# Regrouped score banks in the dilated attention, split up-projection weight loads, and later placement of the norm-gain rows in the FFN down-projection

A Trainium2 kernel in Tile, reviewed for correctness before it was run.

## The reference

~~~python
import math
import jax, jax.numpy as jnp
from jax import lax
import numpy as np
D_MODEL = 1024
BATCH = 1
SEQ = 512
DEPTH = 2
HEAD_DIM = 64
ROPE_THETA = 500000.0
ROPE_DIM = HEAD_DIM // 4
NORM_EPS = 1e-6
Q_BLOCK = 128
A_PAIRS = ((128, 1), (512, 4), (2048, 16))
A_GROUPS = len(A_PAIRS)
A_HEADS = 4
A_OUT = A_HEADS * HEAD_DIM
B_HEADS = 4
B_OUT = B_HEADS * HEAD_DIM
IDX_HEADS = 8
IDX_DIM = 64
TOPK_MAX = 256
C_HEADS = 4
C_VDIM = 2 * HEAD_DIM
C_OUT = C_HEADS * C_VDIM
N_BRANCH = 3
A_IN = A_GROUPS * 3 * A_HEADS * HEAD_DIM
B_IN = 3 * B_HEADS * HEAD_DIM
IDX_IN = IDX_HEADS * IDX_DIM + IDX_DIM + IDX_HEADS
C_QK = C_HEADS * 2 * HEAD_DIM
C_IN = 2 * C_QK + C_OUT
GATE_IN = N_BRANCH * D_MODEL
IN_WIDTH = A_IN + B_IN + IDX_IN + C_IN + GATE_IN
IN_OFFSETS = [A_IN, A_IN + B_IN, A_IN + B_IN + IDX_IN, A_IN + B_IN + IDX_IN + C_IN]
D_FF = ((8 * D_MODEL // 3 + 127) // 128) * 128
CONV_WIDTH = 3
kernel_name = "hybrid_gated_dilated_dsa_diff_block"
def rms_norm(x, g):
    xf = x.astype(jnp.float32)
    y = xf * lax.rsqrt(jnp.mean(xf * xf, axis=-1, keepdims=True) + NORM_EPS)
    return (y * g.astype(jnp.float32)).astype(x.dtype)
def rope_tables(positions):
    inv = ROPE_THETA ** (-jnp.arange(0, ROPE_DIM, 2, dtype=jnp.float32) / ROPE_DIM)
    ang = positions.astype(jnp.float32)[..., None] * inv
    return jnp.cos(ang)[:, :, None, :], jnp.sin(ang)[:, :, None, :]
def apply_partial_rope(x, cos, sin):
    half = ROPE_DIM // 2
    x1 = x[..., :half].astype(jnp.float32)
    x2 = x[..., half:ROPE_DIM].astype(jnp.float32)
    rot = jnp.concatenate([x1 * cos - x2 * sin, x2 * cos + x1 * sin], axis=-1).astype(x.dtype)
    return jnp.concatenate([rot, x[..., ROPE_DIM:]], axis=-1)
def to_blocks(t):
    b, s = t.shape[:2]
    return jnp.moveaxis(t.reshape(b, s // Q_BLOCK, Q_BLOCK, *t.shape[2:]), 1, 0)
def from_blocks(t):
    t = jnp.moveaxis(t, 0, 1)
    return t.reshape(t.shape[0], t.shape[1] * t.shape[2], *t.shape[3:])
def banded_causal_attention(q, k, v, window):
    n, l, h, dh = q.shape
    nb = -(-l // Q_BLOCK)
    pad = nb * Q_BLOCK - l
    padf = lambda t: jnp.pad(t, ((0, 0), (0, pad), (0, 0), (0, 0))).reshape(n, nb, Q_BLOCK, h, dh)
    qb, kb, vb = padf(q), padf(k), padf(v)
    def with_prev(t):
        prev = jnp.pad(t[:, :-1], ((0, 0), (1, 0), (0, 0), (0, 0), (0, 0)))
        return jnp.concatenate([prev, t], axis=2)
    kk, vv = with_prev(kb), with_prev(vb)
    s = jnp.einsum('nbqhd,nbkhd->nbhqk', qb, kk).astype(jnp.float32) * (dh ** -0.5)
    qi = jnp.arange(Q_BLOCK)[:, None] + Q_BLOCK
    kj = jnp.arange(2 * Q_BLOCK)[None, :]
    dist = qi - kj
    band = (dist >= 0) & (dist <= window)
    inside = (jnp.arange(nb)[:, None] * Q_BLOCK - Q_BLOCK + kj) >= 0
    mask = band[None, :, :] & inside[:, None, :]
    s = jnp.where(mask[None, :, None], s, -jnp.inf)
    lse = jax.nn.logsumexp(s, axis=-1)
    p = jnp.exp(s - lse[..., None]).astype(v.dtype)
    o = jnp.einsum('nbhqk,nbkhd->nbqhd', p, vv).reshape(n, nb * Q_BLOCK, h, dh)[:, :l]
    lse = jnp.moveaxis(lse, 2, 3).reshape(n, nb * Q_BLOCK, h)[:, :l]
    return o, lse
def dilated_causal_attention(q, k, v, window, dilation):
    b, s, h, dh = q.shape
    m = s // dilation
    fold = lambda t: t.reshape(b, m, dilation, h, dh).transpose(0, 2, 1, 3, 4).reshape(b * dilation, m, h, dh)
    o, lse = banded_causal_attention(fold(q), fold(k), fold(v), window // dilation)
    o = o.reshape(b, dilation, m, h, dh).transpose(0, 2, 1, 3, 4).reshape(b, s, h, dh)
    lse = lse.reshape(b, dilation, m, h).transpose(0, 2, 1, 3).reshape(b, s, h)
    return o, lse
def mixer_dilated(qkv_a, cos, sin):
    b, s = qkv_a.shape[:2]
    outs, lses = [], []
    for g, (window, dilation) in enumerate(A_PAIRS):
        q = apply_partial_rope(qkv_a[:, :, g, 0], cos, sin)
        k = apply_partial_rope(qkv_a[:, :, g, 1], cos, sin)
        o, lse = dilated_causal_attention(q, k, qkv_a[:, :, g, 2], window, dilation)
        outs.append(o)
        lses.append(lse)
    alpha = jax.nn.softmax(jnp.stack(lses), axis=0).astype(qkv_a.dtype)
    o = jnp.einsum('gbsh,gbshd->bshd', alpha, jnp.stack(outs))
    return o.reshape(b, s, A_OUT)
def mixer_sparse(q, k, v, q_idx, k_idx, w_idx):
    b, s = q.shape[:2]
    topk = min(TOPK_MAX, s // 4)
    kpos = jnp.arange(s)
    starts = jnp.arange(s // Q_BLOCK) * Q_BLOCK
    def block(args):
        qb, qib, wb, start = args
        qpos = start + jnp.arange(Q_BLOCK)
        logits = jnp.einsum('bqhd,bsd->bqhs', qib, k_idx).astype(jnp.float32)
        score = jnp.einsum('bqhs,bqh->bqs', jax.nn.relu(logits), wb.astype(jnp.float32)) * (IDX_DIM ** -0.5)
        score = jnp.where(kpos[None, None, :] <= qpos[None, :, None], score, -jnp.inf)
        _, idx = lax.top_k(score, topk)
        k_sel = jax.vmap(lambda kk, ii: kk[ii])(k, idx)
        v_sel = jax.vmap(lambda vv, ii: vv[ii])(v, idx)
        att = jnp.einsum('bqhd,bqkhd->bhqk', qb, k_sel).astype(jnp.float32) * (HEAD_DIM ** -0.5)
        valid = idx <= qpos[None, :, None]
        att = jnp.where(valid[:, None], att, -jnp.inf)
        p = jax.nn.softmax(att, axis=-1).astype(v.dtype)
        return jnp.einsum('bhqk,bqkhd->bqhd', p, v_sel)
    o = lax.map(block, (to_blocks(q), to_blocks(q_idx), to_blocks(w_idx), starts))
    return from_blocks(o).reshape(b, s, B_OUT)
def mixer_diff(q, k, v, lam, lam_init, subln_g):
    b, s = q.shape[:2]
    kpos = jnp.arange(s)
    starts = jnp.arange(s // Q_BLOCK) * Q_BLOCK
    def block(args):
        qb, start = args
        qpos = start + jnp.arange(Q_BLOCK)
        sc = jnp.einsum('bqhcd,bkhcd->bhcqk', qb, k).astype(jnp.float32) * (HEAD_DIM ** -0.5)
        sc = jnp.where(kpos[None, :] <= qpos[:, None], sc, -jnp.inf)
        p = jax.nn.softmax(sc, axis=-1)
        a = (p[:, :, 0] - lam * p[:, :, 1]).astype(v.dtype)
        return jnp.einsum('bhqk,bkhe->bqhe', a, v)
    o = from_blocks(lax.map(block, (to_blocks(q), starts)))
    o = rms_norm(o, subln_g) * (1.0 - lam_init)
    return o.reshape(b, s, C_OUT)
def mixer_block(xn, cos, sin, w_in, w_br_a, w_br_b, w_br_c, w_out,
                lam_q1, lam_k1, lam_q2, lam_k2, lam_init, subln_g):
    b, s, _ = xn.shape
    proj = xn @ w_in
    pa, pb, pidx, pc, pg = jnp.split(proj, IN_OFFSETS, axis=-1)
    o_a = mixer_dilated(pa.reshape(b, s, A_GROUPS, 3, A_HEADS, HEAD_DIM), cos, sin)
    qkv_b = pb.reshape(b, s, 3, B_HEADS, HEAD_DIM)
    q_b = apply_partial_rope(qkv_b[:, :, 0], cos, sin)
    k_b = apply_partial_rope(qkv_b[:, :, 1], cos, sin)
    q_idx, k_idx, w_idx = jnp.split(pidx, [IDX_HEADS * IDX_DIM, IDX_HEADS * IDX_DIM + IDX_DIM], axis=-1)
    q_idx = apply_partial_rope(q_idx.reshape(b, s, IDX_HEADS, IDX_DIM), cos, sin)
    k_idx = apply_partial_rope(k_idx.reshape(b, s, 1, IDX_DIM), cos, sin)[:, :, 0]
    w_idx = w_idx * (IDX_HEADS ** -0.5)
    o_b = mixer_sparse(q_b, k_b, qkv_b[:, :, 2], q_idx, k_idx, w_idx)
    qc, kc, vc = jnp.split(pc, [C_QK, 2 * C_QK], axis=-1)
    qc = apply_partial_rope(qc.reshape(b, s, C_HEADS * 2, HEAD_DIM), cos, sin).reshape(b, s, C_HEADS, 2, HEAD_DIM)
    kc = apply_partial_rope(kc.reshape(b, s, C_HEADS * 2, HEAD_DIM), cos, sin).reshape(b, s, C_HEADS, 2, HEAD_DIM)
    vc = vc.reshape(b, s, C_HEADS, C_VDIM)
    f32 = jnp.float32
    lam = (jnp.exp(jnp.sum(lam_q1.astype(f32) * lam_k1.astype(f32)))
           - jnp.exp(jnp.sum(lam_q2.astype(f32) * lam_k2.astype(f32))) + lam_init)
    o_c = mixer_diff(qc, kc, vc, lam, lam_init, subln_g)
    gates = jax.nn.sigmoid(pg.reshape(b, s, N_BRANCH, D_MODEL))
    y = (gates[:, :, 0] * (o_a @ w_br_a) + gates[:, :, 1] * (o_b @ w_br_b)
         + gates[:, :, 2] * (o_c @ w_br_c))
    return y @ w_out
def conv_ffn(x, w_up, conv_w, conv_b, w_down):
    s = x.shape[1]
    h = x @ w_up
    hp = jnp.pad(h, ((0, 0), (CONV_WIDTH - 1, 0), (0, 0)))
    h = sum(hp[:, j:j + s] * conv_w[j] for j in range(CONV_WIDTH)) + conv_b
    g, u = jnp.split(h, 2, axis=-1)
    return (jax.nn.gelu(g, approximate=True) * u) @ w_down
def setup_inputs(seed: int = 0) -> dict:
    key = jax.random.key(seed)
    ks = jax.random.split(key, 24)
    f32 = jnp.float32
    dense = lambda k, shape, fan_in: jax.random.normal(k, shape, f32) * (fan_in ** -0.5)
    gain = lambda k, shape: 1.0 + 0.02 * jax.random.normal(k, shape, f32)
    return {
        "x": jax.random.normal(ks[0], (BATCH, SEQ, D_MODEL), f32),
        "positions": jnp.broadcast_to(jnp.arange(SEQ, dtype=jnp.int32), (BATCH, SEQ)),
        "w_in": dense(ks[1], (DEPTH, D_MODEL, IN_WIDTH), D_MODEL),
        "w_br_a": dense(ks[2], (DEPTH, A_OUT, D_MODEL), A_OUT),
        "w_br_b": dense(ks[3], (DEPTH, B_OUT, D_MODEL), B_OUT),
        "w_br_c": dense(ks[4], (DEPTH, C_OUT, D_MODEL), C_OUT),
        "w_out": dense(ks[5], (DEPTH, D_MODEL, D_MODEL), D_MODEL),
        "lam_q1": 0.1 * jax.random.normal(ks[6], (DEPTH, HEAD_DIM), f32),
        "lam_k1": 0.1 * jax.random.normal(ks[7], (DEPTH, HEAD_DIM), f32),
        "lam_q2": 0.1 * jax.random.normal(ks[8], (DEPTH, HEAD_DIM), f32),
        "lam_k2": 0.1 * jax.random.normal(ks[9], (DEPTH, HEAD_DIM), f32),
        "subln_g": gain(ks[10], (DEPTH, C_VDIM)),
        "norm_mix_pre": gain(ks[11], (DEPTH, D_MODEL)),
        "norm_mix_post": gain(ks[12], (DEPTH, D_MODEL)),
        "norm_ffn_pre": gain(ks[13], (DEPTH, D_MODEL)),
        "norm_ffn_post": gain(ks[14], (DEPTH, D_MODEL)),
        "w_ffn_up": dense(ks[15], (DEPTH, D_MODEL, 2 * D_FF), D_MODEL),
        "conv_w": dense(ks[16], (DEPTH, CONV_WIDTH, 2 * D_FF), CONV_WIDTH),
        "conv_b": 0.02 * jax.random.normal(ks[17], (DEPTH, 2 * D_FF), f32),
        "w_ffn_down": dense(ks[18], (DEPTH, D_FF, D_MODEL), D_FF),
    }
def reference(x, positions, w_in, w_br_a, w_br_b, w_br_c, w_out, lam_q1, lam_k1, lam_q2, lam_k2,
              subln_g, norm_mix_pre, norm_mix_post, norm_ffn_pre, norm_ffn_post,
              w_ffn_up, conv_w, conv_b, w_ffn_down):
    cos, sin = rope_tables(positions)
    for layer in range(DEPTH):
        lam_init = 0.8 - 0.6 * math.exp(-0.3 * layer)
        h = mixer_block(rms_norm(x, norm_mix_pre[layer]), cos, sin, w_in[layer], w_br_a[layer],
                        w_br_b[layer], w_br_c[layer], w_out[layer], lam_q1[layer], lam_k1[layer],
                        lam_q2[layer], lam_k2[layer], lam_init, subln_g[layer])
        x = x + rms_norm(h, norm_mix_post[layer])
        h = conv_ffn(rms_norm(x, norm_ffn_pre[layer]), w_ffn_up[layer], conv_w[layer],
                     conv_b[layer], w_ffn_down[layer])
        x = x + rms_norm(h, norm_ffn_post[layer])
    return x
_drawn_inputs = setup_inputs
def setup_inputs(seed=0):
    import zlib
    import numpy as np
    out = dict(_drawn_inputs(seed))
    spreads = {}
    factors = {'lam_q2': 2.692, 'norm_ffn_post': 2.939}
    for name, (base, spread) in spreads.items():
        noise = np.random.default_rng([zlib.crc32(name.encode()), seed]).standard_normal(out[name].shape)
        drawn = base * np.exp(spread * noise) if base else spread * noise
        out[name] = __import__('jax').numpy.asarray(drawn.astype(out[name].dtype))
    for name, factor in factors.items():
        out[name] = (out[name] * factor).astype(out[name].dtype)
    return out
~~~

## The kernel before

This version deadlocked:

~~~text
DeadlockException: Deadlock detected!
Tile u1515_8144 (needed by I-8430, InstTensorCopy from kernel.py::471) is waiting for a slot of tag 'u' of pool 'sb' (bufs=12); all of that tag's slots are held by u1293_6628, u1296_6641, u1307_6716, u1318_6791, u1329_6866, u1340_6941, u1351_7016, u1362_7091, u1373_7166, u1384_7241, u1513_8140, u1514_8142.
Tile mm1564_8502 (needed by I-8514, InstMatmult from kernel.py::144) is waiting for a slot of tag 'mm' of pool 'ps' (bufs=3); all of that tag's slots are held by mm1518_8147, mm1519_8148, mm1520_8149.
Tile wh1583_8656 (needed by I-8659, InstTensorCopy from kernel.py::123) is waiting for a slot of tag 'wh' of pool 'sb' (bufs=5); all of that tag's slots are held by wh1568_8506, wh1571_8536, wh1574_8566, wh1577_8596, wh1580_8626.
Tile wr1588_8715 (needed by I-8718, InstDMACopy from kernel.py::140) is waiting for a slot of tag 'wr' of pool 'sb' (bufs=2); all of that tag's slots are held by wr1582_8655, wr1585_8685.
If the tiles on a line above must be live at the same time, raise bufs= for their tag or give some of them another tag.
  line 685, in kernel: with _tile.TileContext(nc) as tc:
~~~

~~~python
import math
from contextlib import ExitStack
import concourse.bass as bass
import concourse.tile as tile
from concourse import mybir
from concourse.masks import make_identity
from concourse._compat import with_exitstack
F32 = mybir.dt.float32
F32R = mybir.dt.float32r
BF16 = mybir.dt.bfloat16
I32 = mybir.dt.int32
AF = mybir.ActivationFunctionType
ALU = mybir.AluOpType
AX = mybir.AxisListType
P = 128
S = 512
NT = S // P
D = 1024
KT = D // P
DEPTH = 2
HD = 64
DFF = 2816
NF = DFF // P
EPS = 1e-6
NEG = -1e30
MARK = -3e38
OFF_B = 2304
OFF_I = 3072
OFF_C = 3656
OFF_G = 5192
INV_FREQ = [1.0, 0.1939227432012558, 0.03760603070259094, 0.007292664609849453,
            0.0014142135623842478, 0.00027424818836152554, 5.3182957344688475e-05,
            1.0313385246263351e-05]
TWO_PI = [6.28125, 0.0019350051879882812, 3.019813448190689e-07]
TWO_PI_REST = 1.0253376273028358e-11
MAGIC = 12582912.0
@with_exitstack
def tile_trunk(ctx, tc, x, positions, w_in, w_br_a, w_br_b, w_br_c, w_out, lam_q1, lam_k1, lam_q2, lam_k2,
               subln_g, norm_mix_pre, norm_mix_post, norm_ffn_pre, norm_ffn_post,
               w_ffn_up, conv_w, conv_b, w_ffn_down, out):
    nc = tc.nc
    cp = ctx.enter_context(tc.tile_pool(name="cp", bufs=1))
    sb = ctx.enter_context(tc.tile_pool(name="sb", bufs=1))
    ps = ctx.enter_context(tc.tile_pool(name="ps", bufs=1, space=bass.MemoryType.PSUM))
    dr = ctx.enter_context(tc.tile_pool(name="dr", bufs=1, space=bass.MemoryType.DRAM))
    NBUF = dict(u=12, qk=4, v=4, wr=2, wh=5, wl=5, sm=4, pt=4, qr=2, th=2, s=24, s1=2, md=4, wi=1, lp=1, q0=2, cw=1)
    uid = [0]
    def alloc(shape, dtype, tag):
        uid[0] += 1
        return sb.tile(shape, dtype, tag=tag, name=f"{tag}{uid[0]}", bufs=NBUF[tag])
    def palloc(tag):
        uid[0] += 1
        return ps.tile([P, 512], F32, tag=tag, name=f"{tag}{uid[0]}",
                       bufs=dict(mm=3, sc=2, tp=2, pv=1)[tag])
    def small(n=8):
        return alloc([P, n], F32, "s")
    ident = cp.tile([P, P], F32, name="ident")
    make_identity(nc, ident)
    nhalf = cp.tile([P, 4], F32, name="nhalf")
    nc.gpsimd.memset(nhalf, -0.5)
    cmask = cp.tile([P, S], F32, name="cmask")
    nc.gpsimd.memset(cmask, 0.0)
    nc.gpsimd.affine_select(out=cmask[:, 384:512], in_=cmask[:, 384:512], compare_op=ALU.is_ge,
                            fill=NEG, base=0, pattern=[[-1, P]], channel_multiplier=1)
    mk = cp.tile([P, 384], F32, name="mk")
    m0, m12 = mk[:, 0:256], mk[:, 128:384]
    nc.gpsimd.memset(m0, 0.0)
    nc.gpsimd.affine_select(out=m0[:, 0:128], in_=m0[:, 0:128], compare_op=ALU.is_ge,
                            fill=NEG, base=0, pattern=[[1, P]], channel_multiplier=-1)
    nc.gpsimd.affine_select(out=m0[:, 128:256], in_=m0[:, 128:256], compare_op=ALU.is_ge,
                            fill=NEG, base=0, pattern=[[-1, P]], channel_multiplier=1)
    dist = alloc([P, P], I32, "sm")
    nc.gpsimd.iota(dist, pattern=[[-1, P]], base=512, channel_multiplier=1)
    nc.vector.tensor_scalar(dist, dist, 3, None, op0=ALU.bitwise_and)
    distf = alloc([P, P], F32, "sm")
    nc.vector.tensor_copy(distf, dist)
    nc.vector.tensor_scalar(distf, distf, 0.0, NEG, op0=ALU.is_gt, op1=ALU.mult)
    nc.vector.tensor_tensor(m12[:, 128:256], distf, m0[:, 128:256], op=ALU.min)
    pos_n = alloc([4, P], I32, "pt")
    nc.sync.dma_start(pos_n, positions[0].rearrange("(t p) -> t p", p=P))
    pos_p = alloc([P, 4], I32, "pt")
    nc.sync.dma_start(pos_p, positions[0].rearrange("(p r) -> p r", r=4))
    posf_n = alloc([4, P], F32, "pt")
    nc.vector.tensor_copy(posf_n, pos_n)
    posf = alloc([P, 8], F32, "pt")
    tpos = palloc("tp")
    nc.tensor.transpose(tpos[:, 0:4], posf_n, ident[0:4, 0:4])
    nc.vector.tensor_copy(posf[:, 0:4], tpos[:, 0:4])
    nc.vector.tensor_copy(posf[:, 4:8], pos_p)
    ang = alloc([P, 8, 8], F32, "th")
    for f in range(8):
        nc.vector.tensor_scalar(ang[:, :, f], posf, INV_FREQ[f], None, op0=ALU.mult)
    rn = alloc([P, 8, 8], F32, "sm")
    rh = alloc([P, 8, 8], F32, "sm")
    rl = alloc([P, 8, 8], F32, "sm")
    def round_(dst, src, mul):
        nc.vector.tensor_scalar(dst, src, mul, None, op0=ALU.mult)
        nc.vector.tensor_scalar(dst, dst, MAGIC, None, op0=ALU.add)
        nc.vector.tensor_scalar(dst, dst, -MAGIC, None, op0=ALU.add)
    round_(rn, ang, 1.0 / (2.0 * math.pi))
    round_(rh, rn, 1.0 / 4096.0)
    nc.vector.scalar_tensor_tensor(rl, rh, -4096.0, rn, op0=ALU.mult, op1=ALU.add)
    for c in TWO_PI:
        nc.vector.scalar_tensor_tensor(ang, rh, -4096.0 * c, ang, op0=ALU.mult, op1=ALU.add)
        nc.vector.scalar_tensor_tensor(ang, rl, -c, ang, op0=ALU.mult, op1=ALU.add)
    nc.vector.scalar_tensor_tensor(ang, rn, -TWO_PI_REST, ang, op0=ALU.mult, op1=ALU.add)
    nc.vector.tensor_scalar(ang, ang, 3.1415925, -3.1415925, op0=ALU.min, op1=ALU.max)
    cc = cp.tile([P, 8, 2, 8], F32, name="cc")
    sn = cp.tile([P, 8, 8], F32, name="sn")
    nsn = cp.tile([P, 8, 8], F32, name="nsn")
    nc.scalar.activation(sn, ang, AF.Sin)
    nc.vector.tensor_scalar(nsn, sn, -1.0, None, op0=ALU.mult)
    nc.vector.scalar_tensor_tensor(ang, ang, -1.0, ang, op0=ALU.mult, op1=ALU.max)
    nc.vector.tensor_scalar(ang, ang, -1.0, math.pi / 2.0, op0=ALU.mult, op1=ALU.add)
    nc.scalar.activation(cc[:, :, 0, :], ang, AF.Sin)
    nc.vector.tensor_copy(cc[:, :, 1, :], cc[:, :, 0, :])
    xh = cp.tile([P, KT, S], F32R, name="xh")
    xl = cp.tile([P, KT, S], F32R, name="xl")
    xdr = [x[0]] + [dr.tile([S, D], F32, name=f"xd{i}") for i in range(3)] + [out[0]]
    a_scr = [[dr.tile([S, 132], F32, name=f"ascr{l}_{p}") for p in range(2)] for l in range(DEPTH)]
    def split(hi, lo, src, scale=None):
        if scale is None:
            nc.scalar.copy(hi, src)
            nc.vector.tensor_tensor(lo, src, hi.bitcast(F32), op=ALU.subtract)
        else:
            nc.scalar.activation(hi, src, AF.Copy, scale=scale)
            nc.vector.scalar_tensor_tensor(lo, src, scale, hi.bitcast(F32), op0=ALU.mult, op1=ALU.subtract)
    def load_w(shape, srcs):
        n = 1
        for v in shape:
            n *= v
        raw = alloc([P, 1024], F32, "wr")
        hi = alloc([P, 1024], F32R, "wh")
        lo = alloc([P, 1024], F32R, "wl")
        names = " ".join(f"a{i}" for i in range(len(shape)))
        kw = {f"a{i}": v for i, v in enumerate(shape)}
        view = lambda t: t[:, 0:n].rearrange(f"p ({names}) -> p {names}", **kw)
        rv = view(raw)
        for dst, src in srcs(rv):
            nc.sync.dma_start(dst, src)
        split(hi[:, 0:n], lo[:, 0:n], raw[:, 0:n])
        return view(hi), view(lo)
    def mm3(dst, a, b, start, stop):
        nc.tensor.matmul(dst, a[0], b[0], start=start, stop=False)
        nc.tensor.matmul(dst, a[0], b[1], start=False, stop=False)
        nc.tensor.matmul(dst, a[1], b[0], start=False, stop=stop)
    def rstd_from(ms, n=1):
        r = small()
        nc.gpsimd.tensor_tensor(r[:, 0:n], ms, nhalf[:, 0:n], op=ALU.pow)
        return r[:, 0:n]
    def bcast_row(src):
        g = alloc([P, D], F32, "u")
        nc.sync.dma_start(g, src.to_broadcast([P, D]))
        return g
    def pre_norm(xt, t, g, dst):
        junk = alloc([P, D], BF16, "sm")
        ss = small()
        nc.scalar.activation(junk, xt, AF.Square, accum_out=ss[:, 0:1])
        ms = small()
        nc.vector.tensor_scalar(ms[:, 0:1], ss[:, 0:1], 1.0 / D, EPS, op0=ALU.mult, op1=ALU.add)
        r = rstd_from(ms[:, 0:1])
        nc.vector.scalar_tensor_tensor(dst, xt, r, g, op0=ALU.mult, op1=ALU.mult)
        for j in range(2):
            tp = palloc("tp")
            for i in range(4):
                k = 4 * j + i
                nc.tensor.transpose(tp[:, i * P:(i + 1) * P], dst[:, k * P:(k + 1) * P], ident)
            tv = tp.rearrange("p (k c) -> p k c", k=4)
            split(xh[:, 4 * j:4 * j + 4, t * P:(t + 1) * P], xl[:, 4 * j:4 * j + 4, t * P:(t + 1) * P], tv)
    def rope(qr, nh, ti):
        v = qr[:, 0:nh * HD].rearrange("p (h d) -> p h d", h=nh)
        t1 = alloc([P, 6, 16], F32, "s1")
        t2 = alloc([P, 6, 16], F32, "s1")
        c = cc[:, ti].rearrange("p a b -> p (a b)").unsqueeze(1).to_broadcast([P, nh, 16])
        s_ = sn[:, ti].unsqueeze(1).to_broadcast([P, nh, 8])
        ns_ = nsn[:, ti].unsqueeze(1).to_broadcast([P, nh, 8])
        nc.vector.tensor_tensor(t1[:, 0:nh], v[:, :, 0:16], c, op=ALU.mult)
        nc.vector.tensor_tensor(t2[:, 0:nh, 0:8], v[:, :, 8:16], ns_, op=ALU.mult)
        nc.vector.tensor_tensor(t2[:, 0:nh, 8:16], v[:, :, 0:8], s_, op=ALU.mult)
        nc.vector.tensor_tensor(v[:, :, 0:16], t1[:, 0:nh], t2[:, 0:nh], op=ALU.add)
    def xtile(t, perm):
        if perm:
            return lambda k: (xh[:, k, t::4], xl[:, k, t::4])
        return lambda k: (xh[:, k, t * P:(t + 1) * P], xl[:, k, t * P:(t + 1) * P])
    def load_win(l, segs, width):
        ns = len(segs)
        units = []
        for kk in range(4):
            def srcs(rv, kk=kk):
                for i, c0 in enumerate(segs):
                    yield rv[:, :, i, :], w_in[l, kk * 256:(kk + 1) * 256, c0:c0 + width].rearrange(
                        "(k p) c -> p k c", p=P)
            units.append(load_w([2, ns, width], srcs))
        return units
    def proj_tile(units, t, perm, n):
        acc = palloc("mm")
        xs = xtile(t, perm)
        for k in range(KT):
            hi, lo = units[k // 2]
            mm3(acc[:, 0:n], xs(k),
                (hi[:, k % 2].rearrange("p a b -> p (a b)"), lo[:, k % 2].rearrange("p a b -> p (a b)")),
                k == 0, k == KT - 1)
        return acc
    def proj_unit(l, cq, ck, cv, perm):
        units = load_win(l, [cq, ck, cv], P)
        qkT = alloc([P, 2, 2, S], F32R, "qk")
        v = alloc([P, NT, 2, P], F32R, "v")
        for j in range(2):
            raws = []
            for t in (2 * j, 2 * j + 1):
                acc = proj_tile(units, t, perm, 384)
                qr = alloc([P, 384], F32, "qr")
                nc.scalar.copy(qr[:, 0:256], acc[:, 0:256])
                split(v[:, t, 0, :], v[:, t, 1, :], acc[:, 256:384])
                rope(qr, 4, t + (4 if perm else 0))
                raws.append(qr)
            tp = palloc("tp")
            for i in range(2):
                for w in range(2):
                    nc.tensor.transpose(tp[:, (2 * w + i) * P:(2 * w + i + 1) * P],
                                        raws[i][:, w * P:(w + 1) * P], ident)
            tv = tp.rearrange("p (w c) -> p w c", w=2)
            split(qkT[:, 0, :, j * 256:(j + 1) * 256], qkT[:, 1, :, j * 256:(j + 1) * 256], tv)
        return qkT, v
    def qk_mm(dst, qkT, h, q0, k0, n):
        r = slice(h * HD, (h + 1) * HD)
        mm3(dst, (qkT[r, 0, 0, q0:q0 + P], qkT[r, 1, 0, q0:q0 + P]),
            (qkT[r, 0, 1, k0:k0 + n], qkT[r, 1, 1, k0:k0 + n]), True, True)
    def masked_exp(e, sc, mask, mneg, dcol):
        nc.vector.tensor_tensor_reduce(out=e, in0=sc, in1=mask, scale=-0.125, scalar=3e38,
                                       op0=ALU.add, op1=ALU.min, accum_out=mneg)
        nc.scalar.activation(e, e, AF.Exp, bias=mneg, scale=-1.0, accum_out=dcol)
    def transpose_p(e, nb):
        tp = palloc("tp")
        for b in range(nb):
            nc.tensor.transpose(tp[:, b * P:(b + 1) * P], e[:, b * P:(b + 1) * P], ident)
        ph = alloc([P, 512], F32R, "pt")
        pl = alloc([P, 512], F32R, "pt")
        split(ph[:, 0:nb * P], pl[:, 0:nb * P], tp[:, 0:nb * P])
        return ph, pl
    def pv_mm(dst, pT, blocks, vs, c0, c1):
        nb = len(blocks)
        for i, (b, t, v) in enumerate([(b, t, vs) if not isinstance(vs, list) else (b, t, vs[i])
                                       for i, (b, t) in enumerate(blocks)]):
            mm3(dst, (pT[0][:, b * P:(b + 1) * P], pT[1][:, b * P:(b + 1) * P]),
                (v[:, t, 0, c0:c1], v[:, t, 1, c0:c1]), i == 0, i == nb - 1)
    def to_oT(o):
        tp = palloc("tp")
        for t in range(NT):
            nc.tensor.transpose(tp[:, t * P:(t + 1) * P], o[:, t, :], ident)
        oT = alloc([P, 2, S], F32R, "u")
        return oT, tp
    def attn_a0(qkT, v):
        pv = palloc("pv")
        pvv = pv.rearrange("p (t c) -> p t c", t=NT)
        md = alloc([P, 2, NT, 2], F32, "md")
        for t in range(NT):
            nb = 1 if t == 0 else 2
            sc = palloc("sc")
            e = alloc([P, 512], F32, "sm")
            for h in range(2):
                sl = slice(h * nb * P, (h + 1) * nb * P)
                qk_mm(sc[:, sl], qkT, h, t * P, (t + 1 - nb) * P, nb * P)
            for h in range(2):
                sl = slice(h * nb * P, (h + 1) * nb * P)
                masked_exp(e[:, sl], sc[:, sl], m0[:, 256 - nb * P:256], md[:, 0, t, h:h + 1], md[:, 1, t, h:h + 1])
            pT = transpose_p(e, 2 * nb)
            for h in range(2):
                pv_mm(pvv[:, t, h * HD:(h + 1) * HD], pT,
                      [(h * nb + i, t + 1 - nb + i) for i in range(nb)], v, h * HD, (h + 1) * HD)
        o = alloc([P, NT, P], F32, "u")
        nc.vector.tensor_copy(o, pvv)
        return o, md
    def attn_a12(qk1, v1, qk2, v2, scr):
        pv = palloc("pv")
        pvv = pv.rearrange("p (t c) -> p t c", t=NT)
        opk = alloc([P, NT, 132], F32, "u")
        for t in range(NT):
            sc = palloc("sc")
            e = alloc([P, 512], F32, "sm")
            for h in range(2):
                qk_mm(sc[:, h * 256:h * 256 + P], qk1, h, t * P, t * P, P)
                qk_mm(sc[:, h * 256 + P:h * 256 + 256], qk2, h, t * P, t * P, P)
            for h in range(2):
                sl = slice(h * 256, (h + 1) * 256)
                masked_exp(e[:, sl], sc[:, sl], m12, opk[:, t, 130 + h:131 + h], opk[:, t, 128 + h:129 + h])
            pT = transpose_p(e, 4)
            for h in range(2):
                pv_mm(pvv[:, t, h * HD:(h + 1) * HD], pT, [(2 * h, t), (2 * h + 1, t)], [v1, v2],
                      h * HD, (h + 1) * HD)
        nc.vector.tensor_copy(opk[:, :, 0:P], pvv)
        nc.sync.dma_start(scr.rearrange("(i r) c -> i r c", r=NT), opk)
        opn = alloc([P, NT, 132], F32, "u")
        nc.sync.dma_start(opn, scr.rearrange("(t p) c -> p t c", p=P))
        return opn
    def combine_a(o0, md, opn):
        mm_ = alloc([P, NT, 2], F32, "s")
        w = alloc([P, 2, NT, 2], F32, "md")
        nc.vector.tensor_tensor(mm_, md[:, 0], opn[:, :, 130:132], op=ALU.min)
        nc.vector.tensor_tensor(w[:, 0], mm_, md[:, 0], op=ALU.subtract)
        nc.vector.tensor_tensor(w[:, 1], mm_, opn[:, :, 130:132], op=ALU.subtract)
        nc.scalar.activation(w, w, AF.Exp)
        d = alloc([P, NT, 2], F32, "s")
        d2 = alloc([P, NT, 2], F32, "s")
        nc.vector.tensor_tensor(d, w[:, 0], md[:, 1], op=ALU.mult)
        nc.vector.tensor_tensor(d2, w[:, 1], opn[:, :, 128:130], op=ALU.mult)
        nc.vector.tensor_tensor(d, d, d2, op=ALU.add)
        nc.vector.reciprocal(d, d)
        nc.vector.tensor_tensor(w, w, d.unsqueeze(1).to_broadcast([P, 2, NT, 2]), op=ALU.mult)
        on = alloc([P, NT, P], F32, "sm")
        o2 = alloc([P, NT, P], F32, "sm")
        hv = lambda a: a.rearrange("p t (h d) -> p t h d", h=2)
        wb = lambda i: w[:, i].unsqueeze(3).to_broadcast([P, NT, 2, HD])
        nc.vector.tensor_tensor(hv(on), hv(o0), wb(0), op=ALU.mult)
        nc.vector.tensor_tensor(hv(o2), hv(opn[:, :, 0:P]), wb(1), op=ALU.mult)
        nc.vector.tensor_tensor(on, on, o2, op=ALU.add)
        oT, tp = to_oT(on)
        split(oT[:, 0, :], oT[:, 1, :], tp)
        return oT
    def attn_b(qkT, v, masks):
        pv = palloc("pv")
        pvv = pv.rearrange("p (t c) -> p t c", t=NT)
        dd = alloc([P, NT, 2], F32, "s")
        for t in range(NT):
            for h in range(2):
                n = (t + 1) * P
                sc = palloc("sc")
                qk_mm(sc[:, 0:n], qkT, h, t * P, 0, n)
                e = alloc([P, 512], F32, "sm")
                mneg = small()
                masked_exp(e[:, 0:n], sc[:, 0:n], masks[t], mneg[:, 0:1], dd[:, t, h:h + 1])
                pT = transpose_p(e, t + 1)
                pv_mm(pvv[:, t, h * HD:(h + 1) * HD], pT, [(b, b) for b in range(t + 1)], v,
                      h * HD, (h + 1) * HD)
        nc.vector.reciprocal(dd, dd)
        on = alloc([P, NT, P], F32, "sm")
        nc.vector.tensor_tensor(on.rearrange("p t (h d) -> p t h d", h=2),
                                pvv.rearrange("p t (h d) -> p t h d", h=2),
                                dd.unsqueeze(3).to_broadcast([P, NT, 2, HD]), op=ALU.mult)
        oT, tp = to_oT(on)
        split(oT[:, 0, :], oT[:, 1, :], tp)
        return oT
    def attn_c(qkT, v, nlam, subg):
        pv = palloc("pv")
        pvv = pv.rearrange("p (t c) -> p t c", t=NT)
        d = alloc([P, 2, NT], F32, "s")
        for t in range(NT):
            n = (t + 1) * P
            es = []
            for c in range(2):
                sc = palloc("sc")
                qk_mm(sc[:, 0:n], qkT, c, t * P, 0, n)
                e = alloc([P, 512], F32, "sm")
                mneg = small()
                masked_exp(e[:, 0:n], sc[:, 0:n], cmask[:, 384 - t * P:512], mneg[:, 0:1], d[:, c, t:t + 1])
                es.append(e)
            r2 = small()
            nc.vector.reciprocal(r2[:, 0:1], d[:, 1, t:t + 1])
            nc.vector.scalar_tensor_tensor(r2[:, 1:2], d[:, 0, t:t + 1], r2[:, 0:1], nlam,
                                           op0=ALU.mult, op1=ALU.mult)
            nc.vector.scalar_tensor_tensor(es[0][:, 0:n], es[1][:, 0:n], r2[:, 1:2], es[0][:, 0:n],
                                           op0=ALU.mult, op1=ALU.add)
            pT = transpose_p(es[0], t + 1)
            pv_mm(pvv[:, t, :], pT, [(b, b) for b in range(t + 1)], v, 0, P)
        sq = alloc([P, NT, P], F32, "sm")
        nc.scalar.activation(sq, pvv, AF.Square)
        s2 = small()
        nc.vector.tensor_reduce(s2[:, 0:NT], sq, axis=AX.X, op=ALU.add)
        de = small()
        nc.vector.scalar_tensor_tensor(de[:, 0:NT], d[:, 0, :], EPS, d[:, 0, :], op0=ALU.mult, op1=ALU.mult)
        nc.vector.scalar_tensor_tensor(s2[:, 0:NT], s2[:, 0:NT], 1.0 / P, de[:, 0:NT],
                                       op0=ALU.mult, op1=ALU.add)
        r = rstd_from(s2[:, 0:NT], NT)
        on = alloc([P, NT, P], F32, "sm")
        nc.vector.tensor_tensor(on, pvv, r.unsqueeze(2).to_broadcast([P, NT, P]), op=ALU.mult)
        oT, tp = to_oT(on)
        split(oT[:, 0, :], oT[:, 1, :], tp, scale=subg)
        return oT
    def indexer(l):
        ux = load_win(l, [OFF_I], 384)
        uy = load_win(l, [OFF_I + 384], 200)
        qi = [alloc([P, 2, 2, S], F32R, "qk") for _ in range(2)]
        kd = alloc([P, 2, S], F32R, "u")
        wi = alloc([P, NT, 8], F32, "wi")
        for t in range(1, NT):
            acc = proj_tile(ux, t, False, 384)
            qr = alloc([P, 384], F32, "qr")
            nc.scalar.copy(qr, acc[:, 0:384])
            rope(qr, 6, t)
            tp = palloc("tp")
            for b in range(3):
                nc.tensor.transpose(tp[:, b * P:(b + 1) * P], qr[:, b * P:(b + 1) * P], ident)
            split(qi[0][:, 0, :, t * P:(t + 1) * P], qi[0][:, 1, :, t * P:(t + 1) * P],
                  tp[:, 0:256].rearrange("p (b c) -> p b c", b=2))
            split(qi[1][:, 0, 0, t * P:(t + 1) * P], qi[1][:, 1, 0, t * P:(t + 1) * P], tp[:, 256:384])
        for t in range(NT):
            acc = proj_tile(uy, t, False, 200)
            qr = alloc([P, 384], F32, "qr")
            nc.scalar.copy(qr[:, 0:192], acc[:, 0:192])
            nc.scalar.activation(wi[:, t, :], acc[:, 192:200], AF.Copy, scale=float(8 ** -0.5))
            rope(qr, 3, t)
            nc.vector.tensor_copy(qr[:, 192:256], qr[:, 128:192])
            tp = palloc("tp")
            for b in range(2):
                nc.tensor.transpose(tp[:, b * P:(b + 1) * P], qr[:, b * P:(b + 1) * P], ident)
            if t > 0:
                split(qi[1][:, 0, 1, t * P:(t + 1) * P], qi[1][:, 1, 1, t * P:(t + 1) * P], tp[:, 0:128])
            split(kd[:, 0, t * P:(t + 1) * P], kd[:, 1, t * P:(t + 1) * P], tp[:, 128:256])
        wkA = alloc([P, 1024], F32, "u")
        wkB = alloc([P, 1024], F32, "u")
        work = [None, wkB[:, 0:256], wkA[:, 512:896], wkA[:, 0:512]]
        for t in range(1, NT):
            n = (t + 1) * P
            for h in range(8):
                r = slice((h % 2) * HD, (h % 2 + 1) * HD)
                q = qi[h // 4]
                b = (h // 2) % 2
                sc = palloc("sc")
                mm3(sc[:, 0:n], (q[r, 0, b, t * P:(t + 1) * P], q[r, 1, b, t * P:(t + 1) * P]),
                    (kd[r, 0, 0:n], kd[r, 1, 0:n]), True, True)
                rl_ = alloc([P, 512], F32, "sm")
                nc.scalar.activation(rl_[:, 0:n], sc[:, 0:n], AF.Relu)
                nc.vector.scalar_tensor_tensor(work[t], rl_[:, 0:n], wi[:, t, h:h + 1],
                                               cmask[:, 384 - t * P:512] if h == 0 else work[t],
                                               op0=ALU.mult, op1=ALU.add)
        def steps():
            for rnd in range(16):
                for t in range(1, NT):
                    m8 = alloc([P, 8], F32, "s")
                    nc.vector.max(m8, work[t])
                    nc.vector.match_replace(out=work[t], in_to_replace=m8, in_values=work[t], imm_value=MARK)
                    yield
            for t in range(1, NT):
                nc.vector.tensor_scalar(work[t], work[t], MARK * 0.5, NEG, op0=ALU.is_gt, op1=ALU.mult)
            yield
        return [cmask[:, 384:512]] + work[1:], steps()
    def branch(l, gi, w_br, oTs, ys, mode):
        kt = len(oTs)
        cpu = 8 // kt
        wb = None
        for c in range(8):
            if c % cpu == 0:
                w = cpu * P
                def srcs(rv, c=c, w=w):
                    yield rv, w_br[l, :, c * P:c * P + w].rearrange("(k p) c -> p k c", p=P)
                wb = load_w([kt, w], srcs)
            col = OFF_G + gi * D + c * P
            def gsrcs(rv, col=col):
                yield rv, w_in[l, :, col:col + P].rearrange("(k p) c -> p k c", p=P)
            wg = load_w([KT, P], gsrcs)
            acc = palloc("mm")
            for k in range(KT):
                mm3(acc, (wg[0][:, k], wg[1][:, k]), (xh[:, k], xl[:, k]), k == 0, k == KT - 1)
            th = alloc([P, S], F32, "th")
            nc.scalar.activation(th, acc, AF.Tanh, scale=0.5)
            pb = palloc("mm")
            cs = slice((c % cpu) * P, (c % cpu + 1) * P)
            for k in range(kt):
                mm3(pb, (wb[0][:, k, cs], wb[1][:, k, cs]), (oTs[k][:, 0], oTs[k][:, 1]), k == 0, k == kt - 1)
            y = ys[c // 2][:, c % 2]
            if mode == 0:
                nc.vector.scalar_tensor_tensor(y, th, 1.0, pb, op0=ALU.add, op1=ALU.mult)
            else:
                nc.vector.scalar_tensor_tensor(th, th, 1.0, pb, op0=ALU.add, op1=ALU.mult)
                nc.vector.tensor_tensor(y, y, th, op=ALU.add)
            yield c
    def half0(acc, t, h0, q0):
        junk = alloc([P, 512], F32, "sm")
        ss = small()
        nc.scalar.activation(junk, acc, AF.Square, accum_out=ss[:, 0:1])
        nc.vector.tensor_copy(h0[t // 2][:, t % 2], acc)
        nc.vector.tensor_scalar(q0[:, t:t + 1], ss[:, 0:1], 1.0 / D, EPS, op0=ALU.mult, op1=ALU.add)
    def half1(acc, t, h0, q0, gpost, gpre, xsrc, xdst):
        junk = alloc([P, 512], F32, "sm")
        ss = small()
        nc.scalar.activation(junk, acc, AF.Square, accum_out=ss[:, 0:1])
        ms = small()
        nc.vector.scalar_tensor_tensor(ms[:, 0:1], ss[:, 0:1], 1.0 / D, q0[:, t:t + 1], op0=ALU.mult, op1=ALU.add)
        r = rstd_from(ms[:, 0:1])
        xt = alloc([P, D], F32, "u")
        nc.sync.dma_start(xt, xsrc[t * P:(t + 1) * P, :])
        hn = alloc([P, D], F32, "u")
        nc.vector.scalar_tensor_tensor(hn[:, 0:512], h0[t // 2][:, t % 2], r, gpost[:, 0:512],
                                       op0=ALU.mult, op1=ALU.mult)
        nc.vector.scalar_tensor_tensor(hn[:, 512:1024], acc, r, gpost[:, 512:1024], op0=ALU.mult, op1=ALU.mult)
        nc.vector.tensor_tensor(hn, hn, xt, op=ALU.add)
        nc.sync.dma_start(xdst[t * P:(t + 1) * P, :], hn)
        if gpre is not None:
            pre_norm(hn, t, gpre, xt)
    g_first = bcast_row(norm_mix_pre[0:1, :])
    for t in range(NT):
        xt = alloc([P, D], F32, "u")
        nc.sync.dma_start(xt, x[0, t * P:(t + 1) * P, :])
        pre_norm(xt, t, g_first, xt)
    for l in range(DEPTH):
        lam_init = 0.8 - 0.6 * math.exp(-0.3 * l)
        lv = alloc([P, 4, HD], F32, "th")
        for i, src in enumerate((lam_q1, lam_k1, lam_q2, lam_k2)):
            nc.sync.dma_start(lv[:, i, :], src[l:l + 1, :].to_broadcast([P, HD]))
        lp = alloc([P, 2, HD], F32, "th")
        nc.vector.tensor_tensor(lp, lv[:, 0:4:2, :], lv[:, 1:4:2, :], op=ALU.mult)
        ls = small()
        nc.vector.tensor_reduce(ls[:, 0:2], lp, axis=AX.X, op=ALU.add)
        nc.scalar.activation(ls[:, 0:2], ls[:, 0:2], AF.Exp)
        lpar = alloc([P, 4], F32, "lp")
        nlam, subg = lpar[:, 0:1], lpar[:, 1:2]
        nc.vector.tensor_tensor(ls[:, 2:3], ls[:, 0:1], ls[:, 1:2], op=ALU.subtract)
        nc.vector.tensor_scalar(nlam, ls[:, 2:3], lam_init, -1.0, op0=ALU.add, op1=ALU.mult)
        sg = small()
        nc.sync.dma_start(sg[:, 0:1], subln_g[l].rearrange("(p o) -> p o", o=1))
        nc.vector.tensor_scalar(subg, sg[:, 0:1], 1.0 - lam_init, None, op0=ALU.mult)
        masks, topk = indexer(l)
        def run_topk(n):
            for _ in range(n):
                next(topk, None)
        oTa = []
        for p in range(2):
            qkT, v = proj_unit(l, p * P, 256 + p * P, 512 + p * P, False)
            run_topk(3)
            o0, md = attn_a0(qkT, v)
            qk1, v1 = proj_unit(l, 768 + p * P, 1024 + p * P, 1280 + p * P, True)
            run_topk(3)
            qk2, v2 = proj_unit(l, 1536 + p * P, 1792 + p * P, 2048 + p * P, True)
            run_topk(3)
            opn = attn_a12(qk1, v1, qk2, v2, a_scr[l][p])
            oTa.append(combine_a(o0, md, opn))
        ys = [alloc([P, 2, S], F32, "u") for _ in range(4)]
        oTc = []
        ba = branch(l, 0, w_br_a, oTa, ys, 0)
        for h in range(4):
            qkT, v = proj_unit(l, OFF_C + h * P, OFF_C + 512 + h * P, OFF_C + 1024 + h * P, False)
            run_topk(8)
            oTc.append(attn_c(qkT, v, nlam, subg))
            for _ in range(2):
                next(ba)
        run_topk(100)
        oTb = []
        bc = branch(l, 2, w_br_c, oTc, ys, 1)
        for p in range(2):
            qkT, v = proj_unit(l, OFF_B + p * P, OFF_B + 256 + p * P, OFF_B + 512 + p * P, False)
            oTb.append(attn_b(qkT, v, masks))
        for _ in bc:
            pass
        yT = [alloc([P, 2, 2, S], F32R, "qk") for _ in range(4)]
        for c in branch(l, 1, w_br_b, oTb, ys, 1):
            split(yT[c // 2][:, c % 2, 0], yT[c // 2][:, c % 2, 1], ys[c // 2][:, c % 2], scale=0.5)
        gpost = bcast_row(norm_mix_post[l:l + 1, :])
        gpre = bcast_row(norm_ffn_pre[l:l + 1, :])
        h0 = [alloc([P, 2, 512], F32, "u") for _ in range(2)]
        q0 = alloc([P, NT], F32, "q0")
        for hf in range(2):
            units = []
            for kk in range(4):
                def srcs(rv, kk=kk, hf=hf):
                    yield rv, w_out[l, kk * 256:(kk + 1) * 256, hf * 512:(hf + 1) * 512].rearrange(
                        "(k p) c -> p k c", p=P)
                units.append(load_w([2, 512], srcs))
            for t in range(NT):
                acc = palloc("mm")
                for k in range(KT):
                    yk = yT[k // 2]
                    mm3(acc, (yk[:, k % 2, 0, t * P:(t + 1) * P], yk[:, k % 2, 1, t * P:(t + 1) * P]),
                        (units[k // 2][0][:, k % 2], units[k // 2][1][:, k % 2]), k == 0, k == KT - 1)
                if hf == 0:
                    half0(acc, t, h0, q0)
                else:
                    half1(acc, t, h0, q0, gpost, gpre, xdr[2 * l], xdr[2 * l + 1])
        cw = alloc([P, 4, 44], F32, "cw")
        for j in range(2):
            cr = alloc([88, P], F32, "th")
            if j == 0:
                nc.sync.dma_start(cr, conv_w[l, 0:2].rearrange("j (c p) -> (j c) p", p=P))
            else:
                nc.sync.dma_start(cr[0:44], conv_w[l, 2].rearrange("(c p) -> c p", p=P))
                nc.sync.dma_start(cr[44:88], conv_b[l].rearrange("(c p) -> c p", p=P))
            tp = palloc("tp")
            nc.tensor.transpose(tp[:, 0:88], cr, ident[0:88, 0:88])
            nc.vector.tensor_copy(cw[:, 2 * j:2 * j + 2], tp[:, 0:88].rearrange("p (j c) -> p j c", j=2))
        def conv(acc, ct, tag):
            a = alloc([P, S], F32, tag)
            nc.scalar.activation(a, acc, AF.Identity, bias=cw[:, 3, ct:ct + 1], scale=cw[:, 2, ct:ct + 1])
            nc.vector.scalar_tensor_tensor(a[:, 1:S], acc[:, 0:S - 1], cw[:, 1, ct:ct + 1], a[:, 1:S],
                                           op0=ALU.mult, op1=ALU.add)
            nc.vector.scalar_tensor_tensor(a[:, 2:S], acc[:, 0:S - 2], cw[:, 0, ct:ct + 1], a[:, 2:S],
                                           op0=ALU.mult, op1=ALU.add)
            return a
        qkt = None
        acts = []
        NSPLIT = 2
        def ffn_mm(acc, wu, s, lo_, hi_):
            for k in range(KT):
                w = wu[k // 4]
                mm3(acc[:, lo_:hi_], (w[0][:, k % 4, s], w[1][:, k % 4, s]),
                    (xh[:, k, lo_:hi_], xl[:, k, lo_:hi_]), k == 0, k == KT - 1)
        def ffn_w(f):
            wu = []
            for kk in range(2):
                def srcs(rv, kk=kk, f=f):
                    yield rv, w_ffn_up[l, kk * 512:(kk + 1) * 512, :].rearrange(
                        "(k p) (s c) -> p k s c", p=P, s=2)[:, :, :, f * P:(f + 1) * P]
                wu.append(load_w([4, 2, P], srcs))
            return wu
        head = {}
        for hv in range(2):
            for f in range(NSPLIT):
                if hv == 0:
                    head[f] = (ffn_w(f), palloc("mm"), palloc("sc"))
                wu, ag, au = head[f]
                ffn_mm(ag, wu, 0, hv * 256, hv * 256 + 256)
                ffn_mm(au, wu, 1, hv * 256, hv * 256 + 256)
        for f in range(NF):
            if f < NSPLIT:
                wu, ag, au = head[f]
            else:
                wu = ffn_w(f)
                ag, au = palloc("mm"), palloc("sc")
                ffn_mm(ag, wu, 0, 0, S)
                ffn_mm(au, wu, 1, 0, S)
            cg = conv(ag, f, "sm")
            cu = conv(au, NF + f, "pt")
            nc.scalar.activation(cg, cg, AF.Gelu_apprx_tanh)
            nc.vector.tensor_tensor(cg, cg, cu, op=ALU.mult)
            if f < 10:
                a = alloc([P, 2, S], F32R, "u")
            elif f < 14:
                a = alloc([P, 2, S], F32R, "v")
            else:
                if f % 2 == 0:
                    qkt = alloc([P, 2, 2, S], F32R, "qk")
                a = qkt[:, f % 2]
            split(a[:, 0], a[:, 1], cg)
            acts.append(a)
        last = l == DEPTH - 1
        gpost = bcast_row(norm_ffn_post[l:l + 1, :])
        gpre = None if last else bcast_row(norm_mix_pre[l + 1:l + 2, :])
        h0 = [alloc([P, 2, 512], F32, "u") for _ in range(2)]
        q0 = alloc([P, NT], F32, "q0")
        KH = 16
        for hf in range(2):
            tags = ["mm", "mm", "mm", "sc"] if hf == 0 else ["sc", "mm", "mm", "mm"]
            accs = [palloc(tg) for tg in tags]
            units = {}
            def wd(kk):
                def srcs(rv):
                    yield rv, w_ffn_down[l, kk * 256:(kk + 1) * 256, hf * 512:(hf + 1) * 512].rearrange(
                        "(k p) c -> p k c", p=P)
                return load_w([2, 512], srcs)
            def step(k, t):
                w = units[k // 2]
                mm3(accs[t], (acts[k][:, 0, t * P:(t + 1) * P], acts[k][:, 1, t * P:(t + 1) * P]),
                    (w[0][:, k % 2], w[1][:, k % 2]), k == 0, k == NF - 1)
            for k in range(KH):
                if k % 2 == 0:
                    units[k // 2] = wd(k // 2)
                for t in range(NT):
                    step(k, t)
            for kk in range(KH // 2, NF // 2):
                units[kk] = wd(kk)
            for t in range(NT):
                for k in range(KH, NF):
                    step(k, t)
                if hf == 0:
                    half0(accs[t], t, h0, q0)
                else:
                    half1(accs[t], t, h0, q0, gpost, gpre, xdr[2 * l + 1], xdr[2 * l + 2])
_INS = ['x', 'positions', 'w_in', 'w_br_a', 'w_br_b', 'w_br_c', 'w_out', 'lam_q1', 'lam_k1', 'lam_q2', 'lam_k2',
        'subln_g', 'norm_mix_pre', 'norm_mix_post', 'norm_ffn_pre', 'norm_ffn_post',
        'w_ffn_up', 'conv_w', 'conv_b', 'w_ffn_down']
_OUTS = [((1, 512, 1024), 'float32')]
def kernel(**inputs):
    import numpy as _np
    import concourse.bacc as _bacc
    import concourse.tile as _tile
    from concourse import mybir as _mybir
    from concourse.bass_utils import run_bass_kernel_spmd as _run
    nc = _bacc.Bacc("TRN2", target_bir_lowering=False, num_devices=1)
    arrays, args = {}, []
    for name in _INS:
        a = _np.ascontiguousarray(inputs[name])
        arrays[f"in_{name}_dram"] = a
        args.append(nc.dram_tensor(f"in_{name}_dram", a.shape, _mybir.dt.from_np(a.dtype), kind="ExternalInput").ap())
    for i, (shape, dtype) in enumerate(_OUTS):
        dt = _mybir.dt.from_np(_np.dtype(dtype))
        args.append(nc.dram_tensor(f"out_{i}_dram", shape, dt, kind="ExternalOutput").ap())
    with _tile.TileContext(nc) as tc:
        tile_trunk(tc, *args)
    r = _run(nc, [arrays], core_ids=[0])
    got = tuple(r.results[0][f"out_{i}_dram"] for i in range(len(_OUTS)))
    return got[0]
~~~

## The change

The FFN down-projection keeps ten activation tiles and two half-row result tiles in tag `u`, which fills its twelve slots. The post-norm gain rows are therefore loaded only after the first output half has been stored, with an explicit scheduling edge, so they take slots that the activations give up during the second half. The dilated attention now fills each score bank from a single head for two query tiles, so one bank never receives matmuls from two different row groups of the array. The up-projection weights are fetched with two three-dimensional DMAs instead of one four-dimensional DMA.

~~~diff
--- before.py
+++ after.py
@@ -147,11 +147,17 @@
     def rstd_from(ms, n=1):
         r = small()
         nc.gpsimd.tensor_tensor(r[:, 0:n], ms, nhalf[:, 0:n], op=ALU.pow)
         return r[:, 0:n]
-    def bcast_row(src):
+    def order(later, earlier):
+        tc.add_manual_dep(later.ins, earlier.ins.name,
+                          mybir.DependencyInfo(mybir.DependencyClass.NoSync, mybir.DependencyReason.DATA),
+                          reason="order")
+    def bcast_row(src, after=None):
         g = alloc([P, D], F32, "u")
-        nc.sync.dma_start(g, src.to_broadcast([P, D]))
+        i = nc.sync.dma_start(g, src.to_broadcast([P, D]))
+        if after is not None:
+            order(i, after)
         return g
     def pre_norm(xt, t, g, dst):
         junk = alloc([P, D], BF16, "sm")
         ss = small()
@@ -253,41 +259,43 @@
     def attn_a0(qkT, v):
         pv = palloc("pv")
         pvv = pv.rearrange("p (t c) -> p t c", t=NT)
         md = alloc([P, 2, NT, 2], F32, "md")
-        for t in range(NT):
-            nb = 1 if t == 0 else 2
+        for t0, h in ((0, 0), (0, 1), (2, 0), (2, 1)):
             sc = palloc("sc")
             e = alloc([P, 512], F32, "sm")
-            for h in range(2):
-                sl = slice(h * nb * P, (h + 1) * nb * P)
-                qk_mm(sc[:, sl], qkT, h, t * P, (t + 1 - nb) * P, nb * P)
-            for h in range(2):
-                sl = slice(h * nb * P, (h + 1) * nb * P)
+            parts = [(0, 1, 0), (1, 2, P)] if t0 == 0 else [(2, 2, 0), (3, 2, 2 * P)]
+            for t, nb, c0 in parts:
+                qk_mm(sc[:, c0:c0 + nb * P], qkT, h, t * P, (t + 1 - nb) * P, nb * P)
+            for t, nb, c0 in parts:
+                sl = slice(c0, c0 + nb * P)
                 masked_exp(e[:, sl], sc[:, sl], m0[:, 256 - nb * P:256], md[:, 0, t, h:h + 1], md[:, 1, t, h:h + 1])
-            pT = transpose_p(e, 2 * nb)
-            for h in range(2):
+            pT = transpose_p(e, sum(nb for _, nb, _ in parts))
+            for t, nb, c0 in parts:
                 pv_mm(pvv[:, t, h * HD:(h + 1) * HD], pT,
-                      [(h * nb + i, t + 1 - nb + i) for i in range(nb)], v, h * HD, (h + 1) * HD)
+                      [(c0 // P + i, t + 1 - nb + i) for i in range(nb)], v, h * HD, (h + 1) * HD)
         o = alloc([P, NT, P], F32, "u")
         nc.vector.tensor_copy(o, pvv)
         return o, md
     def attn_a12(qk1, v1, qk2, v2, scr):
         pv = palloc("pv")
         pvv = pv.rearrange("p (t c) -> p t c", t=NT)
         opk = alloc([P, NT, 132], F32, "u")
-        for t in range(NT):
+        for t0, h in ((0, 0), (0, 1), (2, 0), (2, 1)):
             sc = palloc("sc")
             e = alloc([P, 512], F32, "sm")
-            for h in range(2):
-                qk_mm(sc[:, h * 256:h * 256 + P], qk1, h, t * P, t * P, P)
-                qk_mm(sc[:, h * 256 + P:h * 256 + 256], qk2, h, t * P, t * P, P)
-            for h in range(2):
-                sl = slice(h * 256, (h + 1) * 256)
+            for j in range(2):
+                t = t0 + j
+                qk_mm(sc[:, j * 256:j * 256 + P], qk1, h, t * P, t * P, P)
+                qk_mm(sc[:, j * 256 + P:j * 256 + 256], qk2, h, t * P, t * P, P)
+            for j in range(2):
+                t = t0 + j
+                sl = slice(j * 256, (j + 1) * 256)
                 masked_exp(e[:, sl], sc[:, sl], m12, opk[:, t, 130 + h:131 + h], opk[:, t, 128 + h:129 + h])
             pT = transpose_p(e, 4)
-            for h in range(2):
-                pv_mm(pvv[:, t, h * HD:(h + 1) * HD], pT, [(2 * h, t), (2 * h + 1, t)], [v1, v2],
+            for j in range(2):
+                t = t0 + j
+                pv_mm(pvv[:, t, h * HD:(h + 1) * HD], pT, [(2 * j, t), (2 * j + 1, t)], [v1, v2],
                       h * HD, (h + 1) * HD)
         nc.vector.tensor_copy(opk[:, :, 0:P], pvv)
         nc.sync.dma_start(scr.rearrange("(i r) c -> i r c", r=NT), opk)
         opn = alloc([P, NT, 132], F32, "u")
@@ -467,10 +475,11 @@
     def half0(acc, t, h0, q0):
         junk = alloc([P, 512], F32, "sm")
         ss = small()
         nc.scalar.activation(junk, acc, AF.Square, accum_out=ss[:, 0:1])
-        nc.vector.tensor_copy(h0[t // 2][:, t % 2], acc)
+        cpy = nc.vector.tensor_copy(h0[t // 2][:, t % 2], acc)
         nc.vector.tensor_scalar(q0[:, t:t + 1], ss[:, 0:1], 1.0 / D, EPS, op0=ALU.mult, op1=ALU.add)
+        return cpy
     def half1(acc, t, h0, q0, gpost, gpre, xsrc, xdst):
         junk = alloc([P, 512], F32, "sm")
         ss = small()
         nc.scalar.activation(junk, acc, AF.Square, accum_out=ss[:, 0:1])
@@ -595,10 +604,12 @@
         def ffn_w(f):
             wu = []
             for kk in range(2):
                 def srcs(rv, kk=kk, f=f):
-                    yield rv, w_ffn_up[l, kk * 512:(kk + 1) * 512, :].rearrange(
-                        "(k p) (s c) -> p k s c", p=P, s=2)[:, :, :, f * P:(f + 1) * P]
+                    for i in range(2):
+                        c0 = i * DFF + f * P
+                        yield rv[:, :, i, :], w_ffn_up[l, kk * 512:(kk + 1) * 512, c0:c0 + P].rearrange(
+                            "(k p) c -> p k c", p=P)
                 wu.append(load_w([4, 2, P], srcs))
             return wu
         head = {}
         for hv in range(2):
@@ -630,10 +641,8 @@
                 a = qkt[:, f % 2]
             split(a[:, 0], a[:, 1], cg)
             acts.append(a)
         last = l == DEPTH - 1
-        gpost = bcast_row(norm_ffn_post[l:l + 1, :])
-        gpre = None if last else bcast_row(norm_mix_pre[l + 1:l + 2, :])
         h0 = [alloc([P, 2, 512], F32, "u") for _ in range(2)]
         q0 = alloc([P, NT], F32, "q0")
         KH = 16
         for hf in range(2):
@@ -659,9 +668,12 @@
             for t in range(NT):
                 for k in range(KH, NF):
                     step(k, t)
                 if hf == 0:
-                    half0(accs[t], t, h0, q0)
+                    cpy = half0(accs[t], t, h0, q0)
+                    if t == NT - 1:
+                        gpost = bcast_row(norm_ffn_post[l:l + 1, :], cpy)
+                        gpre = None if last else bcast_row(norm_mix_pre[l + 1:l + 2, :], cpy)
                 else:
                     half1(accs[t], t, h0, q0, gpost, gpre, xdr[2 * l + 1], xdr[2 * l + 2])
 _INS = ['x', 'positions', 'w_in', 'w_br_a', 'w_br_b', 'w_br_c', 'w_out', 'lam_q1', 'lam_k1', 'lam_q2', 'lam_k2',
         'subln_g', 'norm_mix_pre', 'norm_mix_post', 'norm_ffn_pre', 'norm_ffn_post',
~~~

## The check

The check is the build for the chip, then a run in the instruction-level simulator with its race detector on. The run must end, and the outputs must be finite and agree with the reference within bounds. The ways it can end:

A. it passes
B. a data race: two accesses to the same memory (SBUF, PSUM or DRAM) that nothing orders, a PSUM bank conflict among them
C. a semaphore race: a wait that different increments can meet, or an increment or clear that is not ordered with a wait and can change what the wait sees
D. deadlock or hang: instructions wait on each other for ever, whether the build finds the cycle, the simulator stops, or the run times out
E. NaN or inf turns up in an output or on the way
F. wrong values: finite, but they differ from the reference by more than the check allows
G. a read of memory that was never written or still holds another tile's data, or an access out of bounds
H. the build refuses the kernel: no space, an operand or instruction that the hardware rules do not allow, or a check of the builder such as low-precision accumulation
I. the chip stops the program with an error

## The review, before the run

**Slots of tag `u` (12).** This is the riskiest place. On entering the down-projection, `acts[0..9]` hold 10 slots. `h0[0]` is first written by `half0` at t=0 and `h0[1]` at t=2, which makes 12. The old code wrote `gpost` and `gpre` before `h0`, which matches the holders u1513 and u1514 in the message.

Now `gpost` is the 13th tile at its place in the code, so its DMA must wait. Between it and the release of an activation there must be no other need for `u`. In hf=1 the code up to k=15 uses only `wr`, `wh`, `wl`, `mm` and `sc`. `acts[0]` has its last reader at hf=1, k=0, t=3, and all ten are released by k=9. The gains, then `xt` and `hn`, follow in code order: 2 + 2 + 8 = 12 at most.

Other work must be able to pass the blocked DMA. The old message shows that it does: with u1515 blocked, the weights had reached wr1582 and wr1585, which belong to hf=1.

**The other tags in hf=1.** `accs` takes one `sc` and three `mm`. The second `sc` slot is free, and the three `mm` are released by `half0` at t=0..2, which now has its `h0` slots. Units 8–10 hold three `wh`/`wl` slots, leaving two for the next half. Layer 1 begins with no more live tiles than layer 0, whose indexer, attention, branches and up-projection were scheduled already. With `last`, only `gpost` is loaded.

**The manual edge.** `order(i, after)` gives `later.ins` as the dependent and `earlier.ins.name` as its target. The edge is NoSync between a DMA and a Vector copy, so it orders scheduling only and adds no wait. No data passes between the two. The real hazard is the DMA overwriting an `acts` slot, and the slot's release, which depends on the PE readers, covers it. Even reversed, the edge would not close a cycle: the t=3 copy holds one `sc` bank that hf=1 does not need. This call is new and deserves the least trust.

**`attn_a0`.** For t0=0 the parts are columns 0:128 and 128:384, so three blocks are transposed and 384:512 is neither written nor read. For t0=2 they are 0:256 and 256:512. Key starts are 0, 0, 128 and 256. The masks are `m0[:, 128:256]` for nb=1 and the whole `m0` otherwise. `c0 // P + i` gives blocks 0; 1,2; 0,1; 2,3, which match the columns. Every `md[:, 0/1, t, h]` is written once.

**`attn_a12`.** The blocks `(2*j, t)` and `(2*j+1, t)` pair with `[v1, v2]`. The `opk` columns 128+h and 130+h are filled for all t and h, and 0:128 by the copy, so the DMA to `scr` reads no unwritten byte.

**PSUM.** The Trainium skill's PSUM page says matmuls of different row tiles must not write one bank at the same time. Each `sc` bank now has one `h`, hence one 64-row slice. `attn_b`, `attn_c` and the indexer already use a bank per head. Groups in `pv` are closed one after another, so a later `start` clears only the bits of finished sums. The banks total 3+2+2+1 = 8. In `half0`, ScalarE and VectorE both read `acc`; Tile's same-bank serialisation orders them.

**`ffn_w`.** `c0 = i * DFF + f * P` is the same address as the old `(s c)` view. The shapes are [128,4,128] on both sides, and both `i` halves are written before `split` reads `raw[:, 0:1024]`.

**Space.** No tag, size or `bufs` changes, and the old build had reached slot scheduling.

**Numerics.** Sums are only regrouped by tile. The negated-max softmax, the merge in `combine_a`, and `q0` plus the second half's mean remain right. A near-tie in the top 128 could flip a key; this is an old and small risk.

Chances: A 0.74, B 0.06, C 0.01, D 0.06, E 0.01, F 0.05, G 0.02, H 0.04, I 0.01.

Forecast: A

## The result

The version passed the check.

## Why

**The failure that the change had to remove.** The uid counter lets the old message be read exactly. `gpost` and `gpre` were u1513 and u1514, `h0` was u1515 and u1516, `q0` took 1517, and `accs` took mm1518–1520 and sc1521. Eleven weight loads and four `half0` calls bring the count to sc1563 and mm1564, the first two banks of hf=1.

In code order, the ten `u` tiles from `acts` came first, then both gains. The waiter u1515 came next, at `half0` t=0. The last readers of `acts` come later still, in hf=1. The copy into u1515 needed a slot that only hf=1 could free, hf=1 at t=1 needed an `mm` bank, and `half0` still held all three.

**Why the new order closes.** The gains are now loaded after the copy at t=3 of hf=0. The ten `acts` tiles plus `h0[0]` and `h0[1]` make twelve, so `half0` runs for every t and returns its banks. `gpost` is thirteenth and waits for `acts[0]`, whose last reader is hf=1, k=0, t=3. That step needs banks and weights, and neither depends on the gains. `gpre` takes the next slot, and `half1` first reads `gpost` after k=21.

The gain DMA stands ahead of the weight loads of hf=1 on the same engine, so those loads must pass it. The old message shows passing on VectorE. u1515's copy was blocked there, yet wr1585 already held a slot. It could have one only after the `tensor_tensor` subtract for wr1579 in `split` had been scheduled. The passing run shows that the SP loads pass too.

A small slip would bring the deadlock back. With the gains loaded after t=1, `gpost` would take the twelfth slot and `h0[1]` would wait for a slot of `acts`. The third `mm` bank would stay with t=2, and hf=1, k=0, t=3 could not start (not run).

**The manual edge.** By the rule that tiles of one tag are first written in code order, `h0` precedes the gains without `order(i, after)`. No version without the edge was run, so its need is not settled.

**Score banks.** `for t0, h in ((0, 0), (0, 1), (2, 0), (2, 1))` gives each `sc` bank one head, hence one 64-row slice of the array. The old form put both heads into one bank. It never got past the build, so what the simulator would have said of it is not shown.

The indices follow: `c0 // P + i` gives blocks 0; 1,2; 0,1; 2,3. Keeping `h * nb + i` would have named blocks 2 and 3 for h=1, t=1. `transpose_p` fills only three blocks there, so block 3 would be an unwritten read (not run).

**Up-projection loads.** `c0 = i * DFF + f * P` is the address of the old `(s c)` view, and both `i` halves of `rv` are filled before `split`. Whether the old four-dimensional form would have been refused later is not shown.

**Numerics.** Every block keeps its mask, its maximum and its sum. Only the sharing of tiles changed, and the comparison with the reference passed.

## On a chip

The Trainium skill's page "ScalarE: Activation LUTs" gives measured `exp` errors of up to 165 ULP for inputs in [1,2), so on a chip the softmax, and through it a near-tie in layer 1's top-128 choice, may differ from the reference. How float32r products split into high and low parts round on silicon, and whether the real overlap of matmuls from two heads stays free of bank collisions, no chip run shown settles.

## The review in hindsight

The review was right, and the slot count for tag `u` decided it: ten activations, two `h0` tiles, `gpost` thirteenth, and `acts[0]` free after hf=1, k=0, t=3. It also asked what else hf=1 needs before that release, and found only weights and banks.

One step was thinner than it looked. "Other work must be able to pass the blocked DMA. The old message shows that it does" rests on a case where the blocked instruction was a Vector copy, not a DMA on SP. The message supports passing on the same engine only through the VectorE subtract that had to be scheduled before wr1585 could get its slot. For the SP engine it was an inference, which the run then bore out.

The review gave its least trust to `order`. Its direction was argued to be harmless either way, which fits the pass but was not tested.

## What to carry to other kernels

When long-lived tiles fill a tag, list them in the order of their first writes and ask of each later tile which instruction frees its slot, and whether that instruction needs a bank or buffer that the waiter still holds. Moving a load past the last first write of the tiles that release banks can break such a cycle without more buffers. When score blocks are regrouped in a PSUM bank, check that matmuls of different row tiles do not write one bank at the same time, as the Trainium skill's PSUM page asks, and recompute every block index against the columns really filled.
